# A change to a kernel

A Trainium2 kernel in Tile. Each change is traced through the code before it is run; then its result is given, and at the end why.

## The inputs

From the reference program:

~~~python
D_MODEL = 1024
BATCH = 1
SEQ = 512
DEPTH = 1
CHUNK = 64
Q_BLOCK = 128
HEAD_DIM = 64
H_DIFF = 4
H_FOX = 6
H_CHUNK = 6
N_PREV_CHUNKS = 8
REL_CLIP = 128
D_FF = 2816
CONV_WIDTH = 3
PLE_DIM = 256
EPS = 1e-6
NEG_INF = -1e30
W_DIFF = H_DIFF * HEAD_DIM
W_FOX = H_FOX * HEAD_DIM
W_CHUNK = H_CHUNK * HEAD_DIM
MIX_WIDTH = W_DIFF + W_FOX + W_CHUNK
IN_SIZES = (W_DIFF,) * 5 + (W_FOX,) * 3 + (H_FOX,) + (W_CHUNK,) * 3
IN_COLS = sum(IN_SIZES)
IN_SPLITS = tuple(int(c) for c in np.cumsum(IN_SIZES)[:-1])
ALIBI_SLOPES = tuple(2.0 ** (-8.0 * (h + 1) / H_DIFF) for h in range(H_DIFF))
kernel_name = "hymba_style_chunk_causal_hybrid_block"
_drawn_inputs = setup_inputs
def setup_inputs(seed: int = 0) -> dict:
    key = jax.random.key(seed)
    ks = jax.random.split(key, 20)
    f32 = jnp.float32
    nrm = lambda k, shape, s: jax.random.normal(k, shape, f32) * s
    gain = lambda k, shape: 1.0 + 0.05 * jax.random.normal(k, shape, f32)
    return {
        "x": jax.random.normal(ks[0], (BATCH, SEQ, D_MODEL), f32),
        "p": jax.random.normal(ks[1], (DEPTH, BATCH, SEQ, PLE_DIM), f32),
        "ln_mix": gain(ks[2], (DEPTH, D_MODEL)),
        "w_in": nrm(ks[3], (DEPTH, D_MODEL, IN_COLS), D_MODEL ** -0.5),
        "qk_gain": gain(ks[4], (DEPTH, 6, HEAD_DIM)),
        "lam_params": nrm(ks[5], (DEPTH, 4, HEAD_DIM), 0.1),
        "subln_gain": gain(ks[6], (DEPTH, HEAD_DIM)),
        "fgate_bias": jax.random.uniform(ks[7], (DEPTH, H_FOX), f32, 1.0, 4.0),
        "rel_bias": nrm(ks[8], (DEPTH, H_CHUNK, 2 * REL_CLIP + 1), 0.1),
        "w_out": nrm(ks[9], (DEPTH, MIX_WIDTH, D_MODEL), MIX_WIDTH ** -0.5),
        "ln_ffn": gain(ks[10], (DEPTH, D_MODEL)),
        "w_up": nrm(ks[11], (DEPTH, D_MODEL, 2 * D_FF), D_MODEL ** -0.5),
        "conv_w": nrm(ks[12], (DEPTH, CONV_WIDTH, 2 * D_FF), CONV_WIDTH ** -0.5),
        "conv_b": nrm(ks[13], (DEPTH, 2 * D_FF), 0.02),
        "w_down": nrm(ks[14], (DEPTH, D_FF, D_MODEL), D_FF ** -0.5),
        "ln_ple": gain(ks[15], (DEPTH, D_MODEL)),
        "w_ple_gate": nrm(ks[16], (DEPTH, D_MODEL, D_MODEL), D_MODEL ** -0.5),
        "w_ple_proj": nrm(ks[17], (DEPTH, PLE_DIM, D_MODEL), PLE_DIM ** -0.5),
    }
def setup_inputs(seed=0):
    import zlib
    import numpy as np
    out = dict(_drawn_inputs(seed))
    spreads = {}
    factors = {'subln_gain': 2.674, 'rel_bias': 8.0, 'conv_b': 4.475, 'ln_ple': 21.549}
    for name, (base, spread) in spreads.items():
        noise = np.random.default_rng([zlib.crc32(name.encode()), seed]).standard_normal(out[name].shape)
        drawn = base * np.exp(spread * noise) if base else spread * noise
        out[name] = __import__('jax').numpy.asarray(drawn.astype(out[name].dtype))
    for name, factor in factors.items():
        out[name] = (out[name] * factor).astype(out[name].dtype)
    return out
~~~

## The kernel

This version passes the check below. Parts that the changes do not touch are left out, as marked.

~~~python
from contextlib import ExitStack
import concourse.bass as bass
import concourse.tile as tile
from concourse import mybir
from concourse.masks import make_identity
from concourse._compat import with_exitstack
F32 = mybir.dt.float32
F32R = mybir.dt.float32r
BF16 = mybir.dt.bfloat16
AF = mybir.ActivationFunctionType
ALU = mybir.AluOpType
AX = mybir.AxisListType
P = 128
D = 1024
S = 512
NT = S // P
KD = D // P
HD = 64
FF = 2816
NF = FF // P
PLE = 256
EPS = 1e-6
NEG = -1e30
CLIP = 128
NREL = 2 * CLIP + 1
LAM0 = 0.2
SLOPES = [2.0 ** (-8.0 * (h + 1) / 4) for h in range(4)]
IN_COLS = 3590
C_MIX, C_QK, C_SUB, C_CONV0, C_CONV1, C_PLE, C_CONV2, C_CONVB, C_FGB, C_LAM, NSMALL = (
    0, 8, 14, 16, 60, 104, 112, 156, 200, 206, 462)
PARTS = []
# ... lines 32 to 38 left out
FG_COLS = 2432
@with_exitstack
def kernel_body(ctx: ExitStack, tc: tile.TileContext, x, xt, pt_in, small, g_ffn_in, bias_c,
                             w_in, w_out, w_up, w_down, w_ple_gate, w_ple_proj, out):
    nc = tc.nc
    def f32(ap):
        return ap.bitcast(F32)
    cp = ctx.enter_context(tc.tile_pool(name="cp", bufs=1))
    dp = ctx.enter_context(tc.tile_pool(name="dp", bufs=1, space=bass.MemoryType.DRAM))
    ps = ctx.enter_context(tc.tile_pool(name="ps", bufs=1, space=bass.MemoryType.PSUM))
    class Engine:
        def __init__(self, eng):
            self.eng, self.pinned, self.last = eng, False, None
        def __getattr__(self, op):
            def do(*a, **k):
                ins = getattr(self.eng, op)(*a, **k)
                if self.pinned:
                    tc.keep_in_program_order(ins)
                    self.last = ins.ins
                return ins
            return do
    pe, act, dve = Engine(nc.tensor), Engine(nc.scalar), Engine(nc.vector)
    def bank(tag, name):
        return ps.tile([P, 512], F32, tag=tag, bufs={"z": 2, "s": 2, "t": 3, "o": 1}[tag], name=name)
    h = cp.tile([P, NT, D], F32, tag="h", name="h")
    Th = [cp.tile([P, 4, S], F32R, tag=f"Th{g}", name=f"Th{g}") for g in range(2)]
    Tl = [cp.tile([P, 4, S], F32R, tag=f"Tl{g}", name=f"Tl{g}") for g in range(2)]
    ident = cp.tile([P, P], F32, tag="ident", name="ident")
    make_identity(nc, ident)
    nhalf = cp.tile([P, 8], F32, tag="nhalf", name="nhalf")
    dve.memset(nhalf, -0.5)
    onec = cp.tile([P, 1], F32, tag="onec", name="onec")
    dve.memset(onec, 1.0)
    rstd = cp.tile([P, NT, 4], F32, tag="rstd", name="rstd")
    WARM = 6
    cols = cp.tile([P, 206], F32, tag="cols", name="cols")
    def col(c0, i=0):
        return cols[:, c0 + i : c0 + i + 1]
    pi = ctx.enter_context(tc.tile_pool(name="pi", bufs=1))
    W = {"pool": pi, "n": 768, "raw": 4, "hi": 8, "lo": 8}
    def load_w(src_fn, nk, m, n, name, eng=dve, gain=None, later=False):
        wp, we = W["pool"], W["n"]
        raw = wp.tile([P, we], F32, tag="wraw", bufs=W["raw"], name=f"{name}_r")
        for dst, src in src_fn(raw):
            dma = nc.sync.dma_start(out=dst, in_=src)
            if later:
                tc.keep_in_program_order(dma)
        hi = wp.tile([P, we], F32R, tag="whi", bufs=W["hi"], name=f"{name}_h")
        lo = wp.tile([P, we], F32R, tag="wlo", bufs=W["lo"], name=f"{name}_l")
        hv, lv = (t[:, : nk * n].rearrange("p (k c) -> p k c", k=nk) for t in (hi, lo))
        rv = raw[:, : nk * m].rearrange("p (k c) -> p k c", k=nk)
        if later:
            def split():
                act.copy(hv[:, :, :m], rv)
                eng.tensor_tensor(out=lv[:, :, :m], in0=rv, in1=f32(hv[:, :, :m]), op=ALU.subtract)
                return hv, lv
            return split
        if eng == "dma":
# ... lines 97 to 99 left out
            return hv, lv
        if gain is not None and eng is nc.gpsimd:
            for k in range(nk):
                eng.tensor_scalar(rv[:, k], rv[:, k], gain[:, k : k + 1], 1.0, ALU.mult, ALU.mult)
        if gain is None or eng is nc.gpsimd:
            act.copy(hv[:, :, :m], rv)
            eng.tensor_tensor(out=lv[:, :, :m], in0=rv, in1=f32(hv[:, :, :m]), op=ALU.subtract)
# ... lines 107 to 111 left out
        return hv, lv
    def load_rect(w, k0, nk, c0, ncol, name, eng=dve, gain=None):
        rows = w[k0 * P : (k0 + nk) * P, c0 : c0 + ncol].rearrange("(k p) c -> p k c", p=P)
        return load_w(lambda raw: [(raw[:, : nk * ncol].rearrange("p (k c) -> p k c", k=nk), rows)],
                      nk, ncol, ncol, name, eng, gain)
    def mm3(acc, ah, al, bh, bl, first, last, **k):
        pe.matmul(acc, ah, bh, start=first, stop=False, **k)
        pe.matmul(acc, ah, bl, start=False, stop=False, **k)
        pe.matmul(acc, al, bh, start=False, stop=last, **k)
    def token_stats(t, src, junk, last=False):
        r = rstd[:, t, :]
        ins = act.activation(junk, src, AF.Square, accum_out=r[:, 0:1])
        if last:
            tc.keep_in_program_order(ins)
        nc.gpsimd.tensor_scalar(r[:, 1:2], r[:, 0:1], 1.0 / D, EPS, ALU.mult, ALU.add)
        nc.gpsimd.tensor_tensor(out=r[:, 2:3], in0=r[:, 1:2], in1=nhalf[:, 0:1], op=ALU.pow)
        nc.gpsimd.tensor_scalar(r[:, 3:4], r[:, 2:3], r[:, 2:3], 1.0 / HD, ALU.mult, ALU.mult)
    def split_cols(src, t, g, name, gain=None, tag="t"):
        pt = bank(tag, f"{name}_t{t}_{g}")
        for k in range(4):
            pe.transpose(pt[:, k * P : (k + 1) * P], src[:, k * P : (k + 1) * P], ident)
        v = pt.rearrange("p (k c) -> p k c", k=4)
        dh = Th[g][:, :, t * P : (t + 1) * P]
        dl = Tl[g][:, :, t * P : (t + 1) * P]
        if gain is None:
            act.copy(dh, v)
            dve.tensor_tensor(out=dl, in0=v, in1=f32(dh), op=ALU.subtract)
            return
        gk = [gain[:, 4 * g + k : 4 * g + k + 1] for k in range(4)]
        for k in range(4):
            act.activation(dh[:, k], v[:, k], AF.Copy, scale=gk[k])
        for k in range(4):
            dve.scalar_tensor_tensor(dl[:, k], v[:, k], gk[k], f32(dh[:, k]), ALU.mult, ALU.subtract)
    def tcol(T, k, t):
        return T[k // 4][:, k % 4, t * P : (t + 1) * P]
    p1 = tc.tile_pool(name="p1", bufs=1, side="right")
    ap = p1.__enter__()
    oall = ap.tile([P, 6, S], F32, tag="oall", name="oall")
    def in_w(j, engs=None):
        n = w_in[j].shape[3]
        name = f"{PARTS[j][0]}{'b' if PARTS[j][1] else ''}"
        def load(kk, later):
            return load_w(lambda raw: [(raw[:, : 2 * n].rearrange("p (k c) -> p k c", k=2), w_in[j][kk])],
                          2, n, n, f"{name}_{kk}", engs[kk] if engs else dve, later=later)
        return [lambda later=False, kk=kk: load(kk, later) for kk in range(KD // 2)]
    XB = [oall[:, i, :] for i in range(3)]
    XB += [ap.tile([P, S], F32, tag=tag, bufs=n, name=f"xb{tag}{i}") for tag, n in (("bias", 3), ("fbias", 2)) for i in range(n)]
    WA = h[:, 1:, :].rearrange("p t c -> p (t c)").rearrange("p (k c) -> p k c", k=KD)
    def load_k(k, eng=nc.sync):
        tc.keep_in_program_order(nc.sync.dma_start(out=XB[k], in_=xt[k]))
        tc.keep_in_program_order(eng.dma_start(out=WA[:, k], in_=w_in[0][k // 2][:, k % 2, :]))
    def load_x(t):
        tc.keep_in_program_order(nc.sync.dma_start(out=h[:, t, :], in_=x[t * P : (t + 1) * P, :]))
# ... lines 165 to 174 left out
    def warm(n):
        for _ in range(n):
            pe.transpose(wm[:, 0:P], ident, ident)
    UP, DN = slice(0, HD), slice(HD, P)
    HALF = (UP, DN)
    KL = [[ap.tile([P, S], F32R, tag=f"kl{b}{i}", name=f"kl{b}{i}") for i in range(2)] for b in range(2)]
    KL_FREE = list(KL)
# ... lines 182 to 186 left out
    DONE = set()
    def done(*key):
        DONE.add(key)
    def need(*keys):
        for key in keys:
            assert key in DONE, key
    def stats(t):
        token_stats(t, h[:, t, :], ap.tile([P, D], BF16, tag="e3", bufs=2, name=f"n1_sq{t}"))
        done("n", t)
    warm(WARM)
    z0 = [bank("zzss"[t], f"A0_z{t}") for t in range(NT)]
    def first_products():
        for k in range(KD):
            n = 384
            if k % 2 == 0:
                wh, wl = (pi.tile([P, 768], F32R, tag=f"w{q}", bufs=W[q], name=f"A0_{k // 2}_{q}") for q in ("hi", "lo"))
# ... lines 203 to 230 left out
    fgb = ap.tile([P, 6], F32, tag="fgb", name="fgb")
    tc.keep_in_program_order(nc.gpsimd.dma_start(out=fgb, in_=small[:, C_FGB : C_FGB + 6]))
    lam_t = ap.tile([P, 4, HD], F32, tag="e1", bufs=2, name="lam_t")
    tc.keep_in_program_order(nc.gpsimd.dma_start(out=lam_t, in_=small[:, C_LAM : C_LAM + 256].rearrange("p (j c) -> p j c", j=4)))
    gq = cp.tile([P, 8], F32, tag="gq", name="gq")
# ... lines 236 to 245 left out
    X = {}
    def lam_init():
        lam_p = ap.tile([P, 2, HD], F32, tag="e0", bufs=2, name="lam_p")
        dve.tensor_tensor(out=lam_p[:, 0, :], in0=lam_t[:, 0, :], in1=lam_t[:, 1, :], op=ALU.mult)
        dve.tensor_tensor(out=lam_p[:, 1, :], in0=lam_t[:, 2, :], in1=lam_t[:, 3, :], op=ALU.mult)
        lam_s = ap.tile([P, 4], F32, tag="lams", name="lam_s")
        dve.tensor_reduce(out=lam_s[:, 0:2], in_=lam_p, axis=AX.X, op=ALU.add)
        act.activation(lam_s[:, 2:4], lam_s[:, 0:2], AF.Exp)
        nlam = ap.tile([P, 1], F32, tag="nlam", name="nlam")
        dve.tensor_tensor(out=nlam, in0=lam_s[:, 3:4], in1=lam_s[:, 2:3], op=ALU.subtract)
        nc.gpsimd.tensor_scalar(nlam, nlam, -LAM0, 1.0, ALU.add, ALU.mult)
        X["nlam"] = nlam
    fg = oall[:, 3, :].rearrange("p (t c) -> p t c", t=NT)
    dve.memset(fg, 0.0)
    def qk_sums(z, t, name):
        sq = ap.tile([P, 2 * P], F32, tag="sq", bufs=1, name=f"{name}_sq{t}")
        act.activation(sq, z[:, 0 : 2 * P], AF.Square)
        rs = ap.tile([P, 8], F32, tag="rs", bufs=3, name=f"{name}_rs{t}")
        dve.tensor_reduce(out=rs[:, 0:4], in_=sq.rearrange("p (g c) -> p g c", c=HD), axis=AX.X, op=ALU.add)
        nc.gpsimd.tensor_scalar(rs[:, 0:4], rs[:, 0:4], rstd[:, t, 3:4], EPS, ALU.mult, ALU.add)
        nc.gpsimd.tensor_tensor(out=rs[:, 4:8], in0=rs[:, 0:4], in1=nhalf[:, 0:4], op=ALU.pow)
        return rs
    def qk_scale(z, zn, t, rs):
        dve.scalar_tensor_tensor(zn[:, t, :].rearrange("p (g c) -> p g c", c=HD),
                                       z[:, 0 : 2 * P].rearrange("p (g c) -> p g c", c=HD), rstd[:, t, 2:3],
                                       rs[:, 4:8].unsqueeze(2).broadcast_to([P, 4, HD]), ALU.mult, ALU.mult)
    def feature_cols(zn, j, name):
        pt = bank("t", f"{name}_p")
        for t in range(NT):
            pe.transpose(pt[:, t * P : (t + 1) * P], zn[:, t, j * P : (j + 1) * P], ident)
        return pt
    def move(dst, src):
        nc.gpsimd.tensor_scalar(dst, f32(src), 1.0, 1.0, ALU.mult, ALU.mult)
    def split_q(zn, g, name):
        pt = feature_cols(zn, 0, name)
        q0, q1 = (ap.tile([P, S], F32R, tag="q", bufs=4, name=f"{name}_q{i}") for i in range(2))
        lo = ap.tile([P, S], F32R, tag="ql", bufs=1, name=f"{name}_ql")
        act.activation(q0, pt, AF.Identity, scale=g)
        dve.scalar_tensor_tensor(lo, pt, g, f32(q0), ALU.mult, ALU.subtract)
        move(q1[DN], q0[DN])
        move(q0[DN], lo[UP])
        move(q1[UP], lo[DN])
        return q0, q1
    def split_k(zn, g, name):
        pt = feature_cols(zn, 1, name)
        k0, k1 = (ap.tile([P, S], F32R, tag="k", bufs=4, name=f"{name}_k{i}") for i in range(2))
        kl = KL_FREE.pop(0)
        act.activation(k0, pt, AF.Identity, scale=g)
        for hh in range(2):
            c = HALF[hh]
            dve.scalar_tensor_tensor(kl[hh][c, :], pt[c, :], g[c, :], f32(k0[c, :]), ALU.mult, ALU.subtract)
        move(k1[DN], k0[DN])
        move(k1[UP], k0[DN])
        move(k0[DN], k0[UP])
        return (k0, k1), kl
    GAIN = {"A": 0, "B": 2, "C": 4}
    V, QK, ZN = {}, {}, {}
    def project(ws, n, t, z, evac, prefetch):
        for k in range(KD):
            wh, wl = ws[k // 2]
            mm3(z[:, :n], tcol(Th, k, t), tcol(Tl, k, t), wh[:, k % 2, :], wl[:, k % 2, :], k == 0, k == KD - 1)
            if k < KD - 1:
                yield
        evac()
        for w in prefetch:
            w()
        yield
    def in_unit(pr, part, n, t, ws, prefetch):
        name = f"{pr}{'b' if part else ''}"
        if t == 0:
            ZN[pr, part] = ap.tile([P, NT, 2 * P], F32, tag="zn", bufs=2, name=f"{name}_zn")
            if part == 0:
                V[pr] = ap.tile([P, NT, 2 * P], F32R, tag="V", bufs=3, name=f"{pr}_V")
# ... lines 319 to 322 left out
        def evac():
            if part == 0:
                v = V[pr]
                vh = bass.AP(v.tensor, v[:, t, :].offset, [v.ap[0], [192, 2], [1, HD]])
                zv = z[:, 2 * P : 3 * P].rearrange("p (g c) -> p g c", c=HD)
                act.activation(vh, zv, AF.Copy, scale=rstd[:, t, 2:3])
                dve.scalar_tensor_tensor(v[:, t, HD : HD + P].rearrange("p (g c) -> p g c", c=HD), zv,
                                               rstd[:, t, 2:3], f32(vh), ALU.mult, ALU.subtract)
            elif n > 2 * P:
                dve.scalar_tensor_tensor(fg[:, t, 0:6], z[:, 2 * P : 2 * P + 6], rstd[:, t, 2:3], fgb,
                                               ALU.mult, ALU.add)
            return qk_sums(z, t, name)
        def evac_done(rs=None):
            qk_scale(z, ZN[pr, part], t, rs or evac())
            done("in", pr, part, t)
# ... lines 338 to 340 left out
    def qk_cols(pr, part):
        need(*(("in", pr, part, t) for t in range(NT)))
        g = GAIN[pr[0]]
        zn = ZN[pr, part]
        q = split_q(zn, gq[:, g : g + 1], f"{pr}_q{part}")
        yield
        QK[pr, part] = (q, *split_k(zn, col(C_QK, g + 1), f"{pr}_k{part}"))
        yield
    fk_d = dp.tile([6, S], F32, tag="fk_d", name="fk_d")
    fq = ap.tile([P, NT, 8], F32, tag="fq", name="fq")
    def forget_cumsum():
        need(*(("in", "A0", 1, t) for t in range(NT)))
        xv = fg[:, :, 0:6]
        fa = ap.tile([P, NT, 6], F32, tag="fa", name="fa")
# ... lines 355 to 362 left out
        fs = ap.tile([P, S], F32, tag="bias", bufs=3, name="fs")
        ones = ap.tile([P, S], F32, tag="bias", bufs=3, name="f_ones")
        nc.gpsimd.memset(ones, 1.0)
        dve.tensor_tensor_scan(fs, ones, pf, 0.0, ALU.mult, ALU.add)
        nf = ap.tile([6, S], F32, tag="bias", bufs=3, name="nf")
# ... lines 368 to 376 left out
    ptc = [ap.tile([P, S], F32R, tag=f"ptc{b}", name=f"ptc{b}") for b in range(2)]
    for b in range(2):
        act.activation(ptc[b][:, 0:P], ident, AF.Copy, scale=0.0)
    def head_bias(kind, hd):
        tb = ap.tile([P, S], F32, tag="bias", bufs=3, name=f"bias_{kind}{hd}")
# ... lines 382 to 390 left out
        dg = ap.tile([P, S], F32, tag="fbias", bufs=2, name=f"dg_{hd}")
# ... lines 392 to 395 left out
    def softmax_map(m, hh, qb, bias, rowb, name):
        L = (qb + 1) * P
        N = max(L, 256)
# ... lines 399 to 403 left out
        e = ap.tile([P, L], F32, tag=f"e{qb}", bufs=2, name=f"{name}_e")
        st = ap.tile([P, 4], F32, tag="st", bufs=12, name=f"{name}_st")
# ... lines 406 to 418 left out
    BIAS, PROB, PT, O, PTC_OF = {}, {}, {}, {}, []
# ... lines 420 to 442 left out
    def prob_cols(pr, hh):
        probs = PROB[pr, hh]
        tiles = []
        for kb in range(2):
# ... lines 447 to 450 left out
            th = ap.tile([P, S], F32R, tag="pth", bufs=3, name=f"{pr}_{hh}_pth{kb}")
            tl = ap.tile([P, S], F32R, tag="ptl", bufs=3, name=f"{pr}_{hh}_ptl{kb}")
# ... lines 453 to 469 left out
    def values(pr, hh):
# ... lines 471 to 486 left out
        tmp = ap.tile([P, S], F32, tag="otmp", bufs=1, name=f"{pr}_{hh}_ot")
# ... lines 488 to 492 left out
    def kind_done(pr):
        return pr[0] != "A"
    def subln(pr):
        need(("o_raw", pr, 0), ("o_raw", pr, 1))
        o = O[pr]
        sq = ap.tile([P, S], F32, tag="otmp", bufs=1, name=f"{pr}_osq")
        act.activation(sq, o, AF.Square)
        pm = bank("o", f"{pr}_pm")
        pe.matmul(pm, bones, sq, start=True, stop=True)
        mt = ap.tile([P, S], F32, tag="fbias", bufs=2, name=f"{pr}_mt")
        dve.tensor_scalar(mt, pm, 1.0 / HD, EPS, ALU.mult, ALU.add)
        y = ap.tile([P, S], F32, tag="fbias", bufs=2, name=f"{pr}_y")
# ... lines 505 to 511 left out
        done("o", pr, 1)
        yield
    def split_o(k0, k1, c, eng=dve):
        need(*(("o", pairs[k], hh) for k in range(k0, k1) for hh in range(2)))
        if c.stop == S:
            for k in range(k0, k1):
                done("split", k)
        g, ks = k0 // 4, slice(k0 % 4, (k1 - 1) % 4 + 1)
        o = oall[:, k0 % 6 : (k1 - 1) % 6 + 1, c]
        act.copy(Th[g][:, ks, c], o)
        eng.tensor_tensor(out=Tl[g][:, ks, c], in0=o, in1=f32(Th[g][:, ks, c]), op=ALU.subtract)
    def out_unit(n, t, ks, wts, prefetch):
        acc = bank("s" if n and ks[0] else "z", f"wo_{ks[0]}_{n}_{t}")
        for k in ks:
            mm3(acc, tcol(Th, k, t), tcol(Tl, k, t), wts[k][0][:, 0], wts[k][1][:, 0], k == ks[0], k == ks[-1])
            if k != ks[-1]:
                yield
        hv = h[:, t, n * S : (n + 1) * S]
        dve.tensor_tensor(out=hv, in0=hv, in1=acc, op=ALU.add)
        for w in prefetch:
            w()
        yield
    pairs = ["A0", "A1", "B0", "B1", "B2", "C0", "C1", "C2"]
    steps = {}
    def at(slot, gen, *args, start=1, early=0):
        steps.setdefault(slot, []).append((start, early, gen, args))
    def step(early, g):
        if early:
            with tc.high_priority(offset=early):
                next(g)
        else:
            next(g)
    def run(fill, todo):
        todo = [(start, early, gen(*args)) for start, early, gen, args in todo]
        for j in range(8):
            next(fill, None)
            while todo and j >= todo[0][0]:
                try:
                    step(*todo[0][1:])
                    break
                except StopIteration:
                    todo.pop(0)
        for _ in fill:
            pass
        for _, early, g in todo:
            try:
                while True:
                    step(early, g)
            except StopIteration:
                pass
    T = {
        "A0a": (6, 1), "A0b": (9, 3),
        "fc": (10, 0), "A1a": (15, 2), "A1b": (17, 0), "A0s01": (10, 4), "A0s02": (10, 7),
        "A0p0": (12, 6), "A0s11": (12, 6), "A0v0": (13, 6), "A0s12": (13, 5), "A0p1": (16, 2), "A0v1": (16, 7),
        "A0n": (17, 2), "A1s01": (18, 1), "A1s02": (18, 5), "A1p0": (20, 5), "A1s11": (21, 0), "A1v0": (21, 7),
        "A1s12": (21, 5), "A1p1": (23, 1), "A1v1": (24, 5), "A1n": (27, 2), "B0a": (22, 0), "B0s0": (24, 0),
        "B0s1": (24, 1), "B0p0": (25, 0), "B0v0": (25, 1), "B0p1": (26, 0), "B0v1": (26, 7), "B1a": (24, 2),
        "B1s0": (25, 2), "B1s1": (26, 1), "B1p0": (27, 1), "B1v0": (28, 2), "B1p1": (28, 3), "B1v1": (29, 1),
        "B2a": (28, 4), "B2s0": (29, 5), "B2s1": (30, 4), "B2p0": (30, 7), "B2v0": (32, 1), "B2p1": (32, 1),
        "B2v1": (33, 3), "C0a": (32, 6), "C0s0": (33, 5), "C0s1": (34, 4), "C0p0": (34, 4), "C0v0": (35, 7),
        "C0p1": (36, 0), "C0v1": (36, 4), "C1a": (36, 3), "C1s0": (37, 5), "C1s1": (38, 4), "C1p0": (38, 6),
        "C1v0": (40, 0), "C1p1": (40, 0), "C1v1": (40, 6), "C2a": (40, 2), "C2s0": (41, 3), "C2s1": (42, 1),
        "C2p0": (42, 1), "C2v0": (43, 3), "C2p1": (43, 7), "C2v1": (44, 7), "wA0b": (0, 0), "wA1a": (2, 0),
        "wA1b": (2, 0), "wB0a": (2, 0), "wB1a": (2, 0), "wB2a": (2, 0), "wC0a": (2, 0), "wC1a": (2, 0),
        "wC2a": (2, 0), "wO0": (0, 0), "wO1": (0, 4), "wO6": (0, 4),
    }
    EARLY = {"C1s1": 40, "B1v0": 80, "C0s1": 40, "C2v0": 80, "C1p0": 80, "B2s0": 40, "B0p1": 10, "B0p0": 10, "A0b": 10, "C2v1": 40, "B1p1": 20, "C1s0": 80, "A1b": 10, "A0v1": 40, "C0v1": 10, "C2a": 20, "A1v1": 80, "C2p1": 20, "A1p0": 40, "B2v0": 40, "B0a": 10, "A0s12": 80, "B0v0": 40, "B1s1": 20, "A1s11": 80, "B1p0": 10, "A0s11": 40, "B0s1": 80, "C2p0": 20, "B0s0": 40, "C0p1": 40, "C2s1": 20, "A0s02": 80, "B2a": 20, "A0n": 40, "A1s12": 40, "C0v0": 20, "A0s01": 20, "B2s1": 10}
    def add(key, gen, *args):
        at(T[key][0], gen, *args, start=T[key][1], early=EARLY.get(key, 0))
    def lo_by(key, n):
        a, b = T["w" + key]
        return ([dve] * n + [nc.gpsimd] * min(b, n) + ["dma"] * min(a, n))[-n:]
    add("A0a", qk_cols, "A0", 0)
    add("A0b", qk_cols, "A0", 1)
    add("fc", forget_cumsum)
    add("A1a", qk_cols, "A1", 0)
    add("A1b", qk_cols, "A1", 1)
    for pr in ("A0", "A1"):
        add(pr + "s01", scores, pr, 0, (0, 1))
# ... lines 591 to 607 left out
    for k in steps:
        steps[k].sort(key=lambda x: x[0])
    pe.pinned = True
    wo = {}
    WO_BY = {(k, n): e for n in range(2) for k, e in enumerate(lo_by(f"O{n}", 6))}
    WO_BY.update(zip([(6, 0), (6, 1), (7, 0), (7, 1)], lo_by("O6", 4)))
    def wo_load(k, n):
        def load():
            wo[k, n] = load_rect(w_out, k, 1, n * S, S, f"wo{k}_{n}", WO_BY[k, n])
        return load
    slot = 0
    slot = 4
    act.pinned = dve.pinned = True
    ws_b = first_products()
    act.pinned = dve.pinned = False
    first_done = act.last, dve.last
    lam_init()
    def load_next(f, nxt, j):
        if j > 1:
            nxt.append(f())
            return
        with tc.issue_after(first_done[0]), tc.issue_after(first_done[1]):
            nxt.append(f())
    ws = ws_b
    for j, (pr, part, *_) in enumerate(PARTS[1:], 1):
        n = w_in[j].shape[3]
        nxt = []
        if j + 1 < len(PARTS):
            q = PARTS[j + 1]
            pre = [[lambda f=f, j=j: load_next(f, nxt, j)] for f in in_w(j + 1, lo_by(q[0] + "ab"[q[1]], 4))]
        else:
            pre = [[wo_load(k, 0) for k in ks] for ks in ((0, 1), (2, 3), (4,), (5,))]
# ... lines 640 to 663 left out
    def last_out(t):
        for n in range(2):
            for _ in out_unit(n, t, (6, 7), {k: wo[k, n] for k in (6, 7)}, []):
                pass
    p1.__exit__(None, None, None)
    mp = ctx.enter_context(tc.tile_pool(name="mp", bufs=1, side="right", reuse_waits="tile"))
    def mtmp(dt, m, name):
        return mp.tile([P, S * m], dt, tag="conv", bufs=8, name=name)
    pproj = mp.tile([P, NT, D], F32, tag="pproj", name="pproj")
    g_ffn = mp.tile([P, D], F32, tag="gain", name="g_ffn")
    nc.sync.dma_start(out=g_ffn, in_=g_ffn_in)
    HN = {}
    def ffn_norm(t):
        token_stats(t, h[:, t, :], mtmp(BF16, 2, f"n2_sq{t}"))
        HN[t] = []
        for g in range(2):
            c = slice(g * S, (g + 1) * S)
            hn = mtmp(F32, 1, f"n2_hn{t}_{g}")
            dve.scalar_tensor_tensor(hn, h[:, t, c], rstd[:, t, 2:3], g_ffn[:, c], ALU.mult, ALU.mult)
            HN[t].append(hn)
    def ffn_cols(t):
        for g in range(2):
            split_cols(HN[t][g], t, g, "n2")
    pT, WPP = [], {}
    def ple_cols():
        pin = mp.tile([P, 2, S], F32, tag="pin", bufs=2, name="pin")
        nc.sync.dma_start(out=pin, in_=pt_in.rearrange("k p c -> p k c"))
        for k in range(2):
            pt = pin[:, k]
            th = mp.tile([P, S], F32R, tag=f"pTh{k}", name=f"pTh{k}")
            tl = mp.tile([P, S], F32R, tag=f"pTl{k}", name=f"pTl{k}")
            act.copy(th, pt)
            dve.tensor_tensor(out=tl, in0=pt, in1=f32(th), op=ALU.subtract)
            pT.append((th, tl))
    def ple_load(n):
        WPP[n] = []
        hi = mp.tile([P, 2, S], F32R, tag="gain", name=f"wpp{n}_h")
        lo = mp.tile([P, 2, S], F32R, tag="gainrow", name=f"wpp{n}_l")
        for k in range(2):
            raw = pi.tile([P, 768], F32, tag="wraw", bufs=4, name=f"wpp{k}_{n}_r")[:, :S]
            nc.sync.dma_start(out=raw, in_=w_ple_proj[k * P : (k + 1) * P, n * S : (n + 1) * S])
            act.copy(hi[:, k], raw)
            nc.gpsimd.tensor_tensor(out=lo[:, k], in0=raw, in1=f32(hi[:, k]), op=ALU.subtract)
            WPP[n].append((hi[:, k : k + 1], lo[:, k : k + 1]))
    def ple_unit(n, t):
        acc = bank("zs"[t % 2], f"pp_{n}_{t}")
        for k in range(2):
            a, b = (o[:, t * P : (t + 1) * P] for o in pT[k])
            mm3(acc, a, b, WPP[n][k][0][:, 0], WPP[n][k][1][:, 0], k == 0, k == 1)
        act.copy(pproj[:, t, n * S : (n + 1) * S], acc)
    U, UW = {}, {}
    def load_up(f):
        eng = nc.gpsimd if f == 0 else dve
        def load(c0, nk, name, eng):
            return load_w(lambda raw: [(raw[:, : nk * P], w_up[f][:, c0 * P : (c0 + nk) * P])], nk, P, P, name, eng)
        w6 = [load(6 * g, 6, f"wu{c}", eng) for g, c in enumerate((f, NF + f))]
        w2 = load(12, 4, f"wu{f}_2", dve)
        for g, c in enumerate((f, NF + f)):
            UW[c] = [tuple(w[:, k] for w in w6[g]) for k in range(6)] + [tuple(w[:, 2 * g + k] for w in w2) for k in range(2)]
    def up_part(f, c):
        if f not in UW:
            load_up(f)
        if f not in U:
            U[f] = bank("z" if f < NF else "s", f"u{f}")
        for k in range(KD):
            hi, lo = UW[f][k]
            mm3(U[f][:, c], hi, lo, Th[k // 4][:, k % 4, c], Tl[k // 4][:, k % 4, c], k == 0, k == KD - 1)
    def conv(f):
        u = U[f]
        c = mp.tile([P, S], F32, tag="conv", bufs=8, name=f"c{f}")
        act.activation(c, u, AF.Identity, scale=col(C_CONV2, f), bias=col(C_CONVB, f))
        dve.scalar_tensor_tensor(c[:, 1:], u[:, : S - 1], col(C_CONV1, f), c[:, 1:], ALU.mult, ALU.add)
        dve.scalar_tensor_tensor(c[:, 2:], u[:, : S - 2], col(C_CONV0, f), c[:, 2:], ALU.mult, ALU.add)
        return c
    def ff_half(fs, a, n=2):
        c = slice(a * S // n, (a + 1) * S // n)
        for f in fs:
            up_part(f, c)
            yield
            up_part(NF + f, c)
            yield
    def ff_act(f):
        cg, cv = conv(f), conv(NF + f)
        act.activation(cg, cg, AF.Silu)
        dve.tensor_tensor(out=cg, in0=cg, in1=cv, op=ALU.mult)
        G[f] = cg
    L1A, L2A, L2B, L3, L1, L2, L4 = range(7)
    H = S // 2
    G, LEFT = {}, {}
    def left_tiles(name):
        return tuple(mp.tile([P, 7, H], F32R, tag=tag, bufs=3, name=f"{name}_{tag}") for tag in ("ah", "al"))
    def left(key, r1, r2, hl):
        hi, lo = hl
        tt = dve.tensor_tensor
        sm = mp.tile([P, 4, H], F32, tag="pin", bufs=2, name=f"sm_{key}")
        tt(out=sm[:, 0], in0=r1[:, :H], in1=r1[:, H:], op=ALU.subtract)
        tt(out=sm[:, 1], in0=r1[:, H:], in1=r2[:, H:], op=ALU.add)
        act.copy(hi[:, L1A], r1[:, :H])
        act.copy(hi[:, L2A : L2B + 1], r2.rearrange("p (j c) -> p j c", j=2))
        tt(out=sm[:, 2], in0=sm[:, 1], in1=r1[:, :H], op=ALU.subtract)
        tt(out=sm[:, 3], in0=r2[:, :H], in1=sm[:, 2], op=ALU.subtract)
        ins = act.copy(hi[:, L3:], sm)
        tt(out=lo[:, L1A], in0=r1[:, :H], in1=f32(hi[:, L1A]), op=ALU.subtract)
        tt(out=lo[:, L2A : L2B + 1], in0=r2.rearrange("p (j c) -> p j c", j=2), in1=f32(hi[:, L2A : L2B + 1]), op=ALU.subtract)
        ins_lo = tt(out=lo[:, L3:], in0=sm, in1=f32(hi[:, L3:]), op=ALU.subtract)
        LEFT[key] = hl
        return ins.ins, ins_lo.ins
    def right_load(w, r0, npr, n, name, raws=None):
        raw = {}
        for i, j in ((0, 0), (0, 1), (1, 1), (1, 0)):
            raw[i, j] = raws[2 * i + j] if raws else pi.tile([P, 768], F32, tag="wraw", bufs=4, name=f"{name}_r{i}{j}")
            src = bass.AP(w.tensor, w[(r0 + i) * P : (r0 + i) * P + 1, n * S + j * H : n * S + j * H + H].offset,
                          [[D, P], [2 * P * D, npr], [1, H]])
            nc.sync.dma_start(out=raw[i, j][:, : npr * H].rearrange("p (q c) -> p q c", q=npr), in_=src)
        return {k: v[:, : npr * H] for k, v in raw.items()}, npr, name
    BLOCKS = ("a1", "t1", "b2", "t2", "t3", "a2", "t4")
    def right(loaded, on_dve=("a1",)):
        res = [{} for _ in loaded]
        for what in BLOCKS:
            for i in range(len(loaded)):
                right_step(res[i], *loaded[i], what, on_dve)
        return res
    def right_step(w, raw, npr, name, what, on_dve=()):
        def split(r, tag):
            hi = pi.tile([P, 768], F32R, tag="whi", bufs=8, name=f"{name}_{tag}h")
            lo = pi.tile([P, 768], F32R, tag="wlo", bufs=8, name=f"{name}_{tag}l")
            act.copy(hi[:, : npr * H], r)
            dve.tensor_tensor(out=lo[:, : npr * H], in0=r, in1=f32(hi[:, : npr * H]), op=ALU.subtract)
            return tuple(t[:, : npr * H].rearrange("p (q c) -> p q c", q=npr) for t in (hi, lo))
        def sub(dst, a, b):
            eng = dve if what in on_dve else nc.gpsimd
            eng.tensor_tensor(out=dst, in0=a, in1=b, op=ALU.subtract)
        a1, b1, a2, b2 = raw[0, 0], raw[0, 1], raw[1, 0], raw[1, 1]
        src, ri = {"a1": (a1, 0), "t1": (a1, 4), "b2": (b2, 2), "t2": (b2, 5), "t3": (b1, 6), "a2": (a2, 1), "t4": (a2, 3)}[what]
        w[ri] = split(src, what)
        if what == "a1":
            sub(a1, b1, a1)
        if what == "t1":
            sub(b1, b2, b1)
        if what == "b2":
            sub(b2, b2, a1)
        if what in ("a2", "t2") and 1 in w and 5 in w:
            sub(a2, a2, b2)
    PRODUCTS = ((L1A, 0, "X", True), (L1, 4, "Y", True), (L2, 5, "X", False), (L4, 2, "Y", False),
                (L3, 6, "X", False), (L2A, 1, "Z", True), (L2B, 3, "X", False))
    def seven(name, groups, take, order=None):
        accs, seen = {}, [0] * 7
        for j, i in order or [(j, i) for j in range(7) for i in range(len(groups))]:
            li, ri, an, begins = PRODUCTS[j]
            if begins and not seen[j]:
                accs[an] = bank("o" if an == "Y" else "t", f"{name}_{an}")
            keys, wts = groups[i]
            last = seen[j] == len(groups) - 1
            for q, key in enumerate(keys):
                hi, lo = LEFT[key]
                for t in range(2):
                    c = slice(t * P, (t + 1) * P)
                    mm3(accs[an][:, t * H : (t + 1) * H], hi[:, li, c], lo[:, li, c], wts[ri][0][:, q], wts[ri][1][:, q],
                        begins and not seen[j] and q == 0 and t == 0, last and q == len(keys) - 1, skip_group_check=True)
            seen[j] += 1
            if last:
                take(j, accs[an])
    LAST = [(j, 0) for j in (0, 1, 2, 5, 3, 4, 6)]
    def hblk(b, n, j):
        return h[:, 2 * b : 2 * b + 2, n * S + j * H : n * S + (j + 1) * H]
    def pv(t):
        return t.rearrange("p (b c) -> p b c", b=2)
    def down(fs, n, after=None, order=None):
        wts = right([right_load(w_down, fs[0], len(fs) // 2, n, f"wd{fs[0]}_{n}")])[0]
        def add(b, j, v):
            dve.tensor_tensor(out=hblk(b, n, j), in0=hblk(b, n, j), in1=pv(v), op=ALU.add)
        def take(j, acc):
            for b, c in {0: ((0, 0),), 1: ((1, 1),), 2: ((0, 1),), 3: ((0, 1),), 4: ((1, 1),), 5: ((0, 0),), 6: ((1, 0),)}[j]:
                add(b, c, acc)
            if after is not None:
                after(j)
        seven(f"dn{fs[0]}_{n}", [(range(fs[0], fs[-1], 2), wts)], take, order)
    ple_cols()
    WPP[0] = [load_rect(w_ple_proj, k, 1, 0, S, f"wpp{k}_0", nc.gpsimd) for k in range(2)]
    last_out(0)
    ffn_norm(0)
    last_out(1)
    ffn_norm(1)
    last_out(2)
    ffn_norm(2)
    ffn_cols(0)
    last_out(3)
    ffn_norm(3)
    ffn_cols(1)
    for t in range(NT):
        ple_unit(0, t)
    for j, _ in enumerate(ff_half((0, 1), 0)):
        if j in (0, 2):
            ffn_cols(2 + j // 2)
    for _ in ff_half((0, 1), 1):
        pass
    def left_pair(f, tiles=None):
        left(f, G[f], G[f + 1], tiles or left_tiles(f"g{f}"))
    def up(f):
        for _ in ff_half((f,), 0, 1):
            pass
        ff_act(f)
    for f in (0, 1):
        ff_act(f)
    left_pair(0)
    for f in range(2, 7):
        up(f)
        if f % 2:
            left_pair(f - 1)
    for n in range(2):
        down(range(0, 6), n)
    for f in range(7, 13):
        up(f)
        if f % 2:
            left_pair(f - 1)
    for n in range(2):
        down(range(6, 12), n)
    for f in range(13, 19):
        up(f)
        if f % 2:
            left_pair(f - 1)
    down(range(12, 18), 0)
    up(19)
    down(range(12, 18), 1)
    left_pair(18)
    ple_load(1)
    for f in (20, 21):
        up(f)
    left_pair(20)
    for t in range(NT):
        ple_unit(1, t)
    def cols3(t, g):
        split_cols(h[:, t, g * S : (g + 1) * S], t, g, "n3", tag="s")
    def after(j):
        if j == 2:
            for t in range(NT):
                cols3(t, 0)
        if j == 4:
            for t in range(2):
                cols3(t, 1)
    WG = []
    def gate_load(n):
        WG.append([])
        for k in range(KD):
            hi, lo = load_rect(w_ple_gate, k, 1, n * S, S, f"wg{k}_{n}", gain=col(C_PLE, k))
            WG[n].append((hi[:, 0], lo[:, 0]))
    down(range(18, 22), 0)
    down(range(18, 22), 1, after, LAST)
    for n in range(2):
        gate_load(n)
        for t in range(NT):
            acc = bank("z", f"pg_{n}_{t}")
            for k in range(KD):
                mm3(acc, tcol(Th, k, t), tcol(Tl, k, t), *WG[n][k], k == 0, k == KD - 1)
            if n == 0 and t == 0:
                for i in (2, 3):
                    cols3(i, 1)
                for i in range(NT):
                    token_stats(i, h[:, i, :], mtmp(BF16, 2, f"n3_sq{i}"))
            y = mtmp(F32, 1, f"y{n}_{t}")
            c = slice(n * S, (n + 1) * S)
            act.activation(y, acc, AF.Sigmoid, scale=rstd[:, t, 2:3])
            dve.tensor_tensor(out=y, in0=y, in1=pproj[:, t, c], op=ALU.mult)
            dve.tensor_tensor(out=y, in0=y, in1=h[:, t, c], op=ALU.add)
            nc.sync.dma_start(out=out[t * P : (t + 1) * P, c], in_=y)
_OUTS = [((1, 512, 1024), 'float32')]
def lay_out(inputs, np):
    a = {k: np.asarray(v) for k, v in inputs.items()}
    x, w_in = a["x"][0], a["w_in"][0]
    rows = [a["ln_mix"][0].reshape(KD, P), np.tile(a["qk_gain"][0], (1, 2)), np.tile(a["subln_gain"][0], (2, 2)),
            a["conv_w"][0, 0].reshape(2 * NF, P), a["conv_w"][0, 1].reshape(2 * NF, P), a["ln_ple"][0].reshape(KD, P),
            a["conv_w"][0, 2].reshape(2 * NF, P), a["conv_b"][0].reshape(2 * NF, P),
            np.repeat(a["fgate_bias"][0][:, None], P, 1), np.repeat(a["lam_params"][0].reshape(256, 1), P, 1)]
    res = {"x": x, "xt": x.T.reshape(KD, P, S), "pt_in": a["p"][0, 0].T.reshape(2, P, S),
           "small": np.concatenate(rows).T, "g_ffn_in": np.repeat(a["ln_ffn"][0][None], P, 0)}
    u = np.clip(384 + np.arange(P)[:, None] - np.arange(S)[None, :], -CLIP, CLIP) + CLIP
    res["bias_c"] = a["rel_bias"][0][:, u]
    for j, (_, _, c0, stride, n, extra) in enumerate(PARTS):
        c = np.concatenate([np.arange(P) + c0 + stride * g for g in range(n)] + [np.arange(extra) + FG_COLS])
        res[f"w_in{j}"] = w_in[:, c].reshape(KD // 2, 2, P, len(c)).transpose(0, 2, 1, 3)
    res["w_out"] = a["w_out"][0]
    u = a["w_up"][0].reshape(KD, P, 2, NF, P).transpose(3, 1, 2, 0, 4)
    res["w_up"] = np.concatenate([u[:, :, :, :6].reshape(NF, P, 12 * P), u[:, :, :, 6:].reshape(NF, P, 4 * P)], 2)
    res["w_down"], res["w_ple_gate"], res["w_ple_proj"] = a["w_down"][0], a["w_ple_gate"][0], a["w_ple_proj"][0]
    return {k: np.ascontiguousarray(v) for k, v in res.items()}
def kernel(**inputs):
    import numpy as _np
    import concourse.bacc as _bacc
    import concourse.tile as _tile
    from concourse import mybir as _mybir
    from concourse.bass_utils import run_bass_kernel_spmd as _run
    nc = _bacc.Bacc("TRN2", target_bir_lowering=False, num_devices=1)
    arrays, args = {}, {}
    for name, a in lay_out(inputs, _np).items():
        arrays[f"in_{name}_dram"] = a
        args[name] = nc.dram_tensor(f"in_{name}_dram", a.shape, _mybir.dt.from_np(a.dtype), kind="ExternalInput").ap()
    args["w_in"] = [args.pop(f"w_in{j}") for j in range(len(PARTS))]
    for i, (shape, dtype) in enumerate(_OUTS):
        dt = _mybir.dt.from_np(_np.dtype(dtype))
        args["out"] = nc.dram_tensor(f"out_{i}_dram", shape, dt, kind="ExternalOutput").ap()[0]
    with _tile.TileContext(nc, schedule_with_timeline_sim=True) as tc:
        kernel_body(tc, **args)
    r = _run(nc, [arrays], core_ids=[0])
    got = tuple(r.results[0][f"out_{i}_dram"] for i in range(len(_OUTS)))
    return got[0]
~~~

## The check

Each version is built for the chip and then run in the instruction-level simulator with its race detector on. The run must end, and the outputs must be finite and agree with the reference within bounds. A version can fail by a data race, a semaphore race, a deadlock, NaN or inf, wrong values, a read of memory that it has not written, or a refusal by the build. The simulator fills memory that was never written with NaN and refuses most reads of bytes that still belong to an earlier tile. Tile gives a tile its slot at its first write; tiles of one tag take their slots in the order in which the code first writes them, while other ready work may be reordered; a deadlock over slots is found when the kernel is built.

## Change 1, to the kernel above

~~~diff
--- before.py
+++ after.py
@@ -52,9 +52,9 @@
         def __getattr__(self, op):
             def do(*a, **k):
                 ins = getattr(self.eng, op)(*a, **k)
+                self.last = getattr(ins, "ins", None)
                 if self.pinned:
                     tc.keep_in_program_order(ins)
-                    self.last = ins.ins
                 return ins
             return do
     pe, act, dve = Engine(nc.tensor), Engine(nc.scalar), Engine(nc.vector)
@@ -560,22 +560,21 @@
             except StopIteration:
                 pass
     T = {
-        "A0a": (6, 1), "A0b": (9, 3),
-        "fc": (10, 0), "A1a": (15, 2), "A1b": (17, 0), "A0s01": (10, 4), "A0s02": (10, 7),
-        "A0p0": (12, 6), "A0s11": (12, 6), "A0v0": (13, 6), "A0s12": (13, 5), "A0p1": (16, 2), "A0v1": (16, 7),
-        "A0n": (17, 2), "A1s01": (18, 1), "A1s02": (18, 5), "A1p0": (20, 5), "A1s11": (21, 0), "A1v0": (21, 7),
-        "A1s12": (21, 5), "A1p1": (23, 1), "A1v1": (24, 5), "A1n": (27, 2), "B0a": (22, 0), "B0s0": (24, 0),
-        "B0s1": (24, 1), "B0p0": (25, 0), "B0v0": (25, 1), "B0p1": (26, 0), "B0v1": (26, 7), "B1a": (24, 2),
-        "B1s0": (25, 2), "B1s1": (26, 1), "B1p0": (27, 1), "B1v0": (28, 2), "B1p1": (28, 3), "B1v1": (29, 1),
-        "B2a": (28, 4), "B2s0": (29, 5), "B2s1": (30, 4), "B2p0": (30, 7), "B2v0": (32, 1), "B2p1": (32, 1),
-        "B2v1": (33, 3), "C0a": (32, 6), "C0s0": (33, 5), "C0s1": (34, 4), "C0p0": (34, 4), "C0v0": (35, 7),
-        "C0p1": (36, 0), "C0v1": (36, 4), "C1a": (36, 3), "C1s0": (37, 5), "C1s1": (38, 4), "C1p0": (38, 6),
-        "C1v0": (40, 0), "C1p1": (40, 0), "C1v1": (40, 6), "C2a": (40, 2), "C2s0": (41, 3), "C2s1": (42, 1),
-        "C2p0": (42, 1), "C2v0": (43, 3), "C2p1": (43, 7), "C2v1": (44, 7), "wA0b": (0, 0), "wA1a": (2, 0),
-        "wA1b": (2, 0), "wB0a": (2, 0), "wB1a": (2, 0), "wB2a": (2, 0), "wC0a": (2, 0), "wC1a": (2, 0),
-        "wC2a": (2, 0), "wO0": (0, 0), "wO1": (0, 4), "wO6": (0, 4),
+        "A0a": (4, 6), "A0b": (9, 3), "fc": (11, 0), "A1a": (15, 4), "A1b": (17, 0), "A0s01": (10, 4),
+        "A0s02": (10, 5), "A0p0": (12, 3), "A0s11": (13, 0), "A0v0": (12, 6), "A0s12": (13, 1), "A0p1": (16, 2),
+        "A0v1": (16, 7), "A0n": (17, 0), "A1s01": (18, 1), "A1s02": (18, 4), "A1p0": (20, 5), "A1s11": (20, 6),
+        "A1v0": (21, 7), "A1s12": (21, 3), "A1p1": (23, 1), "A1v1": (24, 5), "A1n": (27, 2), "B0a": (22, 0),
+        "B0s0": (24, 0), "B0s1": (24, 0), "B0p0": (25, 0), "B0v0": (25, 2), "B0p1": (26, 0), "B0v1": (26, 7),
+        "B1a": (24, 2), "B1s0": (25, 4), "B1s1": (26, 1), "B1p0": (27, 1), "B1v0": (28, 1), "B1p1": (29, 0),
+        "B1v1": (29, 3), "B2a": (28, 4), "B2s0": (29, 4), "B2s1": (30, 4), "B2p0": (30, 7), "B2v0": (32, 0),
+        "B2p1": (32, 1), "B2v1": (33, 3), "C0a": (32, 6), "C0s0": (33, 5), "C0s1": (34, 3), "C0p0": (34, 3),
+        "C0v0": (35, 7), "C0p1": (36, 0), "C0v1": (36, 5), "C1a": (36, 3), "C1s0": (37, 5), "C1s1": (38, 4),
+        "C1p0": (38, 5), "C1v0": (40, 0), "C1p1": (40, 0), "C1v1": (40, 6), "C2a": (40, 2), "C2s0": (41, 3),
+        "C2s1": (42, 0), "C2p0": (42, 1), "C2v0": (43, 5), "C2p1": (43, 7), "C2v1": (45, 4), "wA0b": (4, 0),
+        "wA1a": (2, 0), "wA1b": (2, 0), "wB0a": (1, 0), "wB1a": (0, 0), "wB2a": (2, 0), "wC0a": (2, 0),
+        "wC1a": (1, 1), "wC2a": (0, 0), "wO0": (0, 2), "wO1": (3, 4), "wO6": (0, 0),
     }
-    EARLY = {"C1s1": 40, "B1v0": 80, "C0s1": 40, "C2v0": 80, "C1p0": 80, "B2s0": 40, "B0p1": 10, "B0p0": 10, "A0b": 10, "C2v1": 40, "B1p1": 20, "C1s0": 80, "A1b": 10, "A0v1": 40, "C0v1": 10, "C2a": 20, "A1v1": 80, "C2p1": 20, "A1p0": 40, "B2v0": 40, "B0a": 10, "A0s12": 80, "B0v0": 40, "B1s1": 20, "A1s11": 80, "B1p0": 10, "A0s11": 40, "B0s1": 80, "C2p0": 20, "B0s0": 40, "C0p1": 40, "C2s1": 20, "A0s02": 80, "B2a": 20, "A0n": 40, "A1s12": 40, "C0v0": 20, "A0s01": 20, "B2s1": 10}
+    EARLY = {"C1s1": 40, "B1v0": 20, "C2v0": 80, "C1p0": 80, "B2s0": 40, "B0p0": 80, "A0b": 10, "C2v1": 40, "C1s0": 40, "A1b": 10, "A0v1": 20, "C0v1": 20, "C2a": 20, "A1v1": 40, "C2p1": 20, "A1p0": 40, "B0a": 10, "A0s12": 20, "B0v0": 40, "B1s1": 20, "A1s11": 80, "B1p0": 20, "A0s11": 80, "B0s1": 20, "C2p0": 40, "C2s1": 20, "A0s02": 20, "A0n": 10, "A1s12": 40, "C0v0": 20, "A0s01": 20, "B2s1": 10, "C1a": 20, "B1v1": 80, "A1s01": 40, "C1p1": 80, "A0a": 20, "C0s0": 10, "A1s02": 40, "A1p1": 10, "A0p1": 20, "B2p0": 80, "A0v0": 10, "C1v0": 20}
     def add(key, gen, *args):
         at(T[key][0], gen, *args, start=T[key][1], early=EARLY.get(key, 0))
     def lo_by(key, n):
@@ -768,13 +767,11 @@
         ins_lo = tt(out=lo[:, L3:], in0=sm, in1=f32(hi[:, L3:]), op=ALU.subtract)
         LEFT[key] = hl
         return ins.ins, ins_lo.ins
-    def right_load(w, r0, npr, n, name, raws=None):
+    def right_load(r0, npr, n, name, raws=None):
         raw = {}
         for i, j in ((0, 0), (0, 1), (1, 1), (1, 0)):
             raw[i, j] = raws[2 * i + j] if raws else pi.tile([P, 768], F32, tag="wraw", bufs=4, name=f"{name}_r{i}{j}")
-            src = bass.AP(w.tensor, w[(r0 + i) * P : (r0 + i) * P + 1, n * S + j * H : n * S + j * H + H].offset,
-                          [[D, P], [2 * P * D, npr], [1, H]])
-            nc.sync.dma_start(out=raw[i, j][:, : npr * H].rearrange("p (q c) -> p q c", q=npr), in_=src)
+            nc.sync.dma_start(out=raw[i, j][:, : npr * H], in_=w_down[r0 // 6][n, i, j])
         return {k: v[:, : npr * H] for k, v in raw.items()}, npr, name
     BLOCKS = ("a1", "t1", "b2", "t2", "t3", "a2", "t4")
     def right(loaded, on_dve=("a1",)):
@@ -823,21 +820,43 @@
             seen[j] += 1
             if last:
                 take(j, accs[an])
-    LAST = [(j, 0) for j in (0, 1, 2, 5, 3, 4, 6)]
     def hblk(b, n, j):
         return h[:, 2 * b : 2 * b + 2, n * S + j * H : n * S + (j + 1) * H]
     def pv(t):
         return t.rearrange("p (b c) -> p b c", b=2)
-    def down(fs, n, after=None, order=None):
-        wts = right([right_load(w_down, fs[0], len(fs) // 2, n, f"wd{fs[0]}_{n}")])[0]
-        def add(b, j, v):
-            dve.tensor_tensor(out=hblk(b, n, j), in0=hblk(b, n, j), in1=pv(v), op=ALU.add)
-        def take(j, acc):
-            for b, c in {0: ((0, 0),), 1: ((1, 1),), 2: ((0, 1),), 3: ((0, 1),), 4: ((1, 1),), 5: ((0, 0),), 6: ((1, 0),)}[j]:
-                add(b, c, acc)
-            if after is not None:
-                after(j)
-        seven(f"dn{fs[0]}_{n}", [(range(fs[0], fs[-1], 2), wts)], take, order)
+    ADDS = {0: ((0, 0),), 1: ((1, 1),), 2: ((0, 1),), 3: ((0, 1),), 4: ((1, 1),), 5: ((0, 0),), 6: ((1, 0),)}
+    def add_h(n, j, acc):
+        for b, c in ADDS[j]:
+            dve.tensor_tensor(out=hblk(b, n, c), in0=hblk(b, n, c), in1=pv(acc), op=ALU.add)
+    def down(fs, n):
+        wts = right([right_load(fs[0], len(fs) // 2, n, f"wd{fs[0]}_{n}")])[0]
+        seven(f"dn{fs[0]}_{n}", [(range(fs[0], fs[-1], 2), wts)], lambda j, acc: add_h(n, j, acc))
+    def last_right(fs):
+        raws = [pi.tile([P, 768], F32, tag="wraw", bufs=4, name=f"wdl0_r{i}") for i in range(4)], [mtmp(F32, 1, f"wdl1_r{i}") for i in range(4)]
+        loaded = [right_load(fs[0], len(fs) // 2, n, f"wdl{n}", raws[n]) for n in range(2)]
+        res = [{} for _ in loaded]
+        for what in ("a1", "a2", "t1", "b2", "t2", "t3", "t4"):
+            for n in range(2):
+                right_step(res[n], *loaded[n], what, ("a1",))
+            if what == "a2":
+                yield
+        yield res
+    def last_down(fs, wts, after):
+        accs = [{}, {}]
+        for j in (0, 5, 1, 2, 3, 4, 6):
+            li, ri, an, begins = PRODUCTS[j]
+            for n in range(2):
+                if begins:
+                    accs[n][an] = bank({"X": "z", "Y": "s", "Z": "t"}[an], f"dl{n}_{an}")
+                acc = accs[n][an]
+                for q, f in enumerate(range(fs[0], fs[-1], 2)):
+                    hi, lo = LEFT[f]
+                    for t in range(2):
+                        c = slice(t * P, (t + 1) * P)
+                        mm3(acc[:, t * H : (t + 1) * H], hi[:, li, c], lo[:, li, c], wts[n][ri][0][:, q], wts[n][ri][1][:, q],
+                            begins and q == 0 and t == 0, q == len(fs) // 2 - 1, skip_group_check=True)
+                add_h(n, j, acc)
+            after(j)
     ple_cols()
     WPP[0] = [load_rect(w_ple_proj, k, 1, 0, S, f"wpp{k}_0", nc.gpsimd) for k in range(2)]
     last_out(0)
@@ -846,11 +865,13 @@
     ffn_norm(1)
     last_out(2)
     ffn_norm(2)
+    for t in range(2):
+        ple_unit(0, t)
     ffn_cols(0)
     last_out(3)
     ffn_norm(3)
     ffn_cols(1)
-    for t in range(NT):
+    for t in range(2, NT):
         ple_unit(0, t)
     for j, _ in enumerate(ff_half((0, 1), 0)):
         if j in (0, 2):
@@ -887,28 +908,31 @@
     down(range(12, 18), 1)
     left_pair(18)
     ple_load(1)
-    for f in (20, 21):
-        up(f)
+    up(20)
+    load_up(21)
+    wdl = last_right(range(18, 22))
+    next(wdl)
+    behind = act.last, dve.last
+    for _ in ff_half((21,), 0, 1):
+        pass
+    with tc.issue_after(behind[0]), tc.issue_after(behind[1]):
+        ff_act(21)
     left_pair(20)
     for t in range(NT):
         ple_unit(1, t)
     def cols3(t, g):
-        split_cols(h[:, t, g * S : (g + 1) * S], t, g, "n3", tag="s")
+        split_cols(h[:, t, g * S : (g + 1) * S], t, g, "n3")
     def after(j):
-        if j == 2:
-            for t in range(NT):
-                cols3(t, 0)
-        if j == 4:
+        if j in (4, 6):
             for t in range(2):
-                cols3(t, 1)
+                cols3(t, j == 6)
     WG = []
     def gate_load(n):
         WG.append([])
         for k in range(KD):
             hi, lo = load_rect(w_ple_gate, k, 1, n * S, S, f"wg{k}_{n}", gain=col(C_PLE, k))
             WG[n].append((hi[:, 0], lo[:, 0]))
-    down(range(18, 22), 0)
-    down(range(18, 22), 1, after, LAST)
+    last_down(range(18, 22), next(wdl), after)
     for n in range(2):
         gate_load(n)
         for t in range(NT):
@@ -917,7 +941,8 @@
                 mm3(acc, tcol(Th, k, t), tcol(Tl, k, t), *WG[n][k], k == 0, k == KD - 1)
             if n == 0 and t == 0:
                 for i in (2, 3):
-                    cols3(i, 1)
+                    for g in range(2):
+                        cols3(i, g)
                 for i in range(NT):
                     token_stats(i, h[:, i, :], mtmp(BF16, 2, f"n3_sq{i}"))
             y = mtmp(F32, 1, f"y{n}_{t}")
@@ -944,7 +969,11 @@
     res["w_out"] = a["w_out"][0]
     u = a["w_up"][0].reshape(KD, P, 2, NF, P).transpose(3, 1, 2, 0, 4)
     res["w_up"] = np.concatenate([u[:, :, :, :6].reshape(NF, P, 12 * P), u[:, :, :, 6:].reshape(NF, P, 4 * P)], 2)
-    res["w_down"], res["w_ple_gate"], res["w_ple_proj"] = a["w_down"][0], a["w_ple_gate"][0], a["w_ple_proj"][0]
+    for f in range(0, NF, 6):
+        w = a["w_down"][0][f * P : (f + 6) * P]
+        w = w.reshape(-1, 2, P, 2, 2, S // 2).transpose(3, 1, 4, 2, 0, 5)
+        res[f"w_down{f // 6}"] = w.reshape(2, 2, 2, P, -1)
+    res["w_ple_gate"], res["w_ple_proj"] = a["w_ple_gate"][0], a["w_ple_proj"][0]
     return {k: np.ascontiguousarray(v) for k, v in res.items()}
 def kernel(**inputs):
     import numpy as _np
@@ -957,6 +986,7 @@
     for name, a in lay_out(inputs, _np).items():
         arrays[f"in_{name}_dram"] = a
         args[name] = nc.dram_tensor(f"in_{name}_dram", a.shape, _mybir.dt.from_np(a.dtype), kind="ExternalInput").ap()
+    args["w_down"] = [args.pop(f"w_down{i}") for i in range((NF + 5) // 6)]
     args["w_in"] = [args.pop(f"w_in{j}") for j in range(len(PARTS))]
     for i, (shape, dtype) in enumerate(_OUTS):
         dt = _mybir.dt.from_np(_np.dtype(dtype))
~~~

### Trace

1. Hunks in order.
- `Engine.do`: `self.last` is now set on every call.
- `T`, `EARLY`: new slots, priorities and low-part engines for the attention steps.
- `right_load`: reads `w_down[r0 // 6][n, i, j]` into `wraw` tiles or into given `raws`.
- `down` loses `after` and `order`; new `last_right` (tags `wraw`, `conv`, `whi`, `wlo`) and `last_down` (banks `z`, `s`, `t`).
- `ple_unit(0, 0..1)` moves ahead of `ffn_cols(0)`.
- Tail: `up(20)`, `load_up(21)`, the first part of `last_right`, then the f=21 matmuls; `ff_act(21)` under `issue_after`.
- `cols3` moves from tag `s` to `t`; new `after`.
- Gate loop: `cols3(i, g)` for i in 2, 3 and both g.
- `lay_out`, `kernel`: four `w_down` tensors.

2. Layout. For f=0, 768 rows reshape to (q=3, i, p, n, j, 256); `transpose(3, 1, 4, 2, 0, 5)` gives (n, i, j, p, q, c). The row is `(2q+i)*P+p`, as in the old AP. For f=18 the slice has 512 rows, q=2, last dim 512 = `npr * H`. `r0 // 6` gives 0, 1, 2, 3 and `(22 + 5) // 6 = 4`. Shapes and indices match.

3. `first_done = act.last, dve.last` is read straight after `first_products()`. It could differ only through lines in `first_products` that are left out. The schedule is checked by `need` asserts, some of them in bodies that are also left out, as is the `"dma"` arm of `load_w`; no finding rests on them. The `w` entries keep their length: `lo_by("A0b", 4)` gives four `"dma"`, `lo_by("O1", 6)` gives three gpsimd and three `"dma"`.

4. In-place order in `last_right`: a1, a2, t1, b2, t2, t3, t4. Write the blocks as A1, B1, A2, B2.
- a1: `w[0]=A1`, then a1 = B1−A1.
- a2: `w[1]=A2`; `5 in w` is false, no subtraction.
- t1: `w[4]=B1−A1`, then b1 = B2−B1.
- b2: `w[2]=B2`, then b2 = B2−B1+A1.
- t2: `w[5]` takes that; 1 and 5 are both in `w`, so a2 = A2−b2.
- t3, t4: `w[6]`, `w[3]` as with `BLOCKS`.
All seven operands equal the old ones. `raws[2*i+j]` from `mtmp(F32, 1)` are 512 wide, which is the slice used.

5. Do the `whi` slots (8, `wlo` alike) close a cycle? First writes in order: up21 three tiles (1-3), a1 n0, n1, a2 n0, n1 (4-7), t1 n0, n1 (8, 9), b2 (10, 11), t2 (12, 13), t3 (14, 15), t4 (16, 17). With `pe.pinned = True` the matmul order is up21, `ple_unit(1, ·)`, then j = 0 (a1), 5 (a2), 1 (t1), 2 (t2), 3 (b2), 4, 6. Tiles 1-3 free after the f=21 matmuls, which need none of 4-7. Tiles 4-11 then fill eight slots; t2 needs a1 freed by j=0, which needs only 4, 5 and `LEFT`. t3 takes the a2 slots after j=5, t4 the t1 slots after j=1. `ple_load(1)` holds its weights in `gain` and `gainrow`. The chain unwinds.

6. `wraw` (4): `load_up(21)` takes three, freed by their splits; the four `wdl0_r` follow. Those hold every slot until t4, and the next writer is `gate_load(0)`, later in the code.

7. `conv` (8): live at the peak are `G[20]` (c20), four `wdl1_r`, then c21 and c43: seven. c42 is freed by the multiply in `ff_act(20)`; c18, c19 by `left_pair(18)`. `ff_act(21)` finds room. `behind` names the a2 split for n=1 on ScalarE and VectorE, which needs `whi` tile 7; tiles 1-7 fit once up20 has finished, so that edge is satisfiable.

8. `ah`/`al` (3): g12, g14, g16 are freed by `down(range(12, 18), 1)`, before g18 and g20 are written.

9. PSUM in `last_down`. Tags total 2+2+3+1 = 8 banks. X takes both `z` at j=0, Z two `t` at j=5, Y both `s` at j=1. Earlier `z`, `s` users (u21, u43, `pp_1_*`) are drained by `conv` and `act.copy`. Z is released after `add_h(n, 5, ·)`, so `after(4)` has all three `t` banks.

10. Accumulation. The Trainium skill, PSUM — Partial Sum Buffer, states that `first_mm` clears the bits of the whole bank and that a later matmul overwrites where a bit is clear. At q=0, t=0 the start clears the bank; t=1 overwrites columns 256-511; q=1 adds. X runs j=0, 2, 4, 6 with reads by `add_h` between, on one tile, so Tile orders them. Y runs j=1, 3 and Z runs j=5. The partial sums added are those of `seven`.

11. Is `h` final when `cols3` reads it? `hblk(0, n, c)` holds tokens t=0, 1: (0,0) gets j=0, 5 and (0,1) gets j=2, 3, for both n. It is final after j=3, so `after(4)` (g=False, index 0) and `after(6)` (g=True, index 1) read finished rows. Rows t=2, 3 finish at j=6, before the gate loop. `g * S` and `Th[g]` work with a bool.

12. Gate loop. `pg_0_0` reads `tcol(Th, k, 0)` for k=0..7, written by `cols3(0, False)` and `cols3(0, True)`. t=1 likewise. t=2, 3 are written for both g inside `n == 0 and t == 0`, ahead of their matmuls. `Th` was last read by the f=21 matmuls, earlier in the code. `gate_load(0)` asks for eight `whi` slots; all `last_right` tiles free by j=6, which precedes the gate matmuls. The `z` banks free after `add_h(n, 6, ·)`.

13. Moved `ple_unit(0, 0..1)`: `pT` and `WPP[0]` are written above. `WPP[0]` holds two `whi` tiles until `ple_unit(0, 3)`, still ahead of `load_up(0)`. Banks `z`, `s` are each drained before `last_out(3)` reuses them.

14. Space: no new tag, no `bufs` change. Operands: `sub` on GpSimd reads SBUF only; `add_h` has one PSUM input.

15. Weighing. No printed line yields a fault. The riskiest new access is the `whi`/`wlo` ring with two weight sets live; the order `(0, 5, 1, 2, 3, 4, 6)` against `("a1", "a2", "t1", "b2", "t2", "t3", "t4")` closes it with exactly eight slots. Next is `cols3` reading `h`, closed by `if j in (4, 6)`. What remains is the retimed attention schedule, some of whose bodies are left out. The forecast is a pass.

Verdict before the run: it passes the check (chance of passing: 80 in 100).

### Result

The version passed the check. It also gave the right result on a Trainium2 chip.

## Why change 1 passed

A near version deadlocked:

~~~text
DeadlockException: Deadlock detected!
Tile wu21_r_6971 (needed by I-6972, InstDMACopy from kernel.py::83) is waiting for a slot of tag 'wraw' of pool 'pi' (bufs=4); all of that tag's slots are held by wdl0_r0_6937, wdl0_r1_6938, wdl0_r2_6939, wdl0_r3_6940.
If the tiles on a line above must be live at the same time, raise bufs= for their tag or give some of them another tag.
  line 994, in kernel: with _tile.TileContext(nc, schedule_with_timeline_sim=True) as tc:
~~~

From that version to this one (the hunks that bear on the fault; one other is left out):

~~~diff
--- before.py
+++ after.py
@@ -911,4 +910,5 @@
     ple_load(1)
     up(20)
+    load_up(21)
     wdl = last_right(range(18, 22))
     next(wdl)
~~~

The tightest place is the `wraw` ring (`bufs=4`) in the tail. `last_right` puts four raw blocks, `wdl0_r0` to `wdl0_r3`, into all four slots and yields after `a2`. The earliest last read of any of them comes after that yield: `wdl0_r0` is still read by the `t1` split and by `sub(b2, b2, a1)`.

The line that keeps it right is `load_up(21)` ahead of `wdl = last_right(range(18, 22))`. Its three raw tiles pass through the ring and are freed by their own splits before the four blocks take it. Afterwards `if f not in UW` skips the load inside `ff_half((21,), 0, 1)`.

The near version lacks that line, so `up_part` loads after `next(wdl)`. Its message shows `wu21_r_6971` waiting for a `wraw` slot, all held by `wdl0_r0_6937` to `wdl0_r3_6940`. The message does not print the closing edge; it likely comes from the check's rule that tiles of one tag are first written in code order. The `whi` tile of `t1` then follows the `whi` tile of `wu21`, which needs `wu21_r`, which needs a slot that frees only after `t1`. That deadlock arises at build, so no program reached a chip.

The trace in hindsight. Step 6 decided it: `load_up(21)` takes and frees its three `wraw` tiles before the four `wdl0_r` arrive. One phrase there is false: "Those hold every slot until t4". Only `wdl0_r2` lasts to `t4`; `wdl0_r0` is last read in the `b2` step, `wdl0_r3` in `t2`, `wdl0_r1` in `t3`. Step 15 ranked the `whi`/`wlo` ring as the riskiest access and did not name `load_up(21)`; the near version failed on `wraw`. Its phrase "exactly eight slots" overstates how tight that ring is: `t2` needs only the two `b2` tiles and its own live once j = 0, 5 and 1 have run, so the `last_right` tiles do not depend on the eighth slot. Steps 3 and 15 left the retimed attention schedule, `first_done` and the `"dma"` arm open on left-out lines; the simulator pass and the right result on the chip settle them for these inputs.

To carry over. When a generator loads tiles into every slot of a tag and yields before their last reads, list each first write to that tag between the yield and the resume, including loads hidden behind a guard such as `if f not in UW`. Check whether the reads that would free a slot are ordered, through another tag, behind that write.
